# A change to a kernel

A Trainium2 kernel in Tile for eight cores. Each change is traced through the code before it is run; then its result is given, and at the end why.

## The inputs

From the reference program:

~~~python
D_MODEL = 1024
BATCH = 1
SEQ = 1024
DEPTH = 1
SSD_HEADS = 16
SSD_HEAD_DIM = 64
SSD_INNER = SSD_HEADS * SSD_HEAD_DIM
SSD_GROUPS = 2
SSD_STATE = 128
SSD_BC = SSD_GROUPS * SSD_STATE
SSD_CONV = 4
SSD_CONV_DIM = SSD_INNER + 2 * SSD_BC
SSD_CHUNK = 128
DT_MIN = 0.001
DT_MAX = 0.1
ATT_HEADS = 16
ATT_KV_HEADS = 4
ATT_HEAD_DIM = 64
ATT_INNER = ATT_HEADS * ATT_HEAD_DIM
IDX_HEADS = 8
IDX_DIM = 64
TOPK_MAX = 256
Q_BLOCK = 128
MIX_WIDTH = SSD_INNER + ATT_INNER
IN_SPLITS = (SSD_INNER, SSD_CONV_DIM, SSD_HEADS,
             ATT_INNER, ATT_KV_HEADS * ATT_HEAD_DIM, ATT_KV_HEADS * ATT_HEAD_DIM,
             IDX_HEADS * IDX_DIM, IDX_DIM, IDX_HEADS)
D_IN_PROJ = sum(IN_SPLITS)
D_FF = 2816
FFN_CONV = 3
LN_EPS = 1e-5
RMS_EPS = 1e-5
DEEPNORM_ALPHA = (2 * DEPTH) ** 0.25
DEEPNORM_BETA = (8 * DEPTH) ** -0.25
kernel_name = "hymba_ssd_dsa_convffn_deepnorm"
_first_inputs = setup_float32
_narrow_inputs = setup_float32
~~~

The reference program's inputs, by name, type and shape, before any split over the cores:

~~~text
x: bfloat16 [1, 1024, 1024]
w_in: bfloat16 [1, 1024, 4696]
ssd_conv_w: bfloat16 [1, 4, 1536]
ssd_conv_b: bfloat16 [1, 1536]
dt_bias: bfloat16 [1, 16]
a_log: bfloat16 [1, 16]
d_skip: bfloat16 [1, 16]
ssd_norm_g: bfloat16 [1, 1024]
idx_k_norm_g: bfloat16 [1, 64]
idx_k_norm_b: bfloat16 [1, 64]
w_out: bfloat16 [1, 2048, 1024]
ln1_g: bfloat16 [1, 1024]
ln1_b: bfloat16 [1, 1024]
ffn_w_up: bfloat16 [1, 1024, 5632]
ffn_conv_w: bfloat16 [1, 3, 5632]
ffn_conv_b: bfloat16 [1, 5632]
ffn_w_down: bfloat16 [1, 2816, 1024]
ln2_g: bfloat16 [1, 1024]
ln2_b: bfloat16 [1, 1024]
~~~

## The kernel

This version passes the check below. Parts that the changes do not touch are left out, as marked.

~~~python
import concourse.bass as bass
from concourse import mybir
from concourse.masks import make_identity
BF = mybir.dt.bfloat16
F32 = mybir.dt.float32
I8 = mybir.dt.int8
I16 = mybir.dt.int16
I32 = mybir.dt.int32
ALU = mybir.AluOpType
ACTF = mybir.ActivationFunctionType
AX = mybir.AxisListType
RG = [list(range(8))]
ALPHA = 2.0 ** 0.25
NEG = -1.0e30
INVIS = -1.875
INVIS_KEY = -0x3FF0
SC_SCALE = 2.0 ** -60
TOPK = 256
MASK8 = -128.0
DMA_DEPTH = 3
def input_shard_spec():
    return {"x": (None, ("core_a", "core_b", "hbm"), None)}
def kernel(tc, ins, outs):
    nc = tc.nc
    V, S, G, PE, SP = nc.vector, nc.scalar, nc.gpsimd, nc.tensor, nc.sync
# ... lines 26 to 33 left out
    with es:
        const = es.enter_context(tc.sbuf_pool(name="const", bufs=1))
# ... lines 36 to 40 left out
        def ps1(shape, dt=F32, tag="ps1"):
            return psA.tile(shape, dt, name=tag, tag=tag)
        def ps2(shape, dt=F32):
            return psB.tile(shape, dt, name="ps2", tag="ps2")
        def wslot(name="wslot"):
            return wpool.tile([128, 8192], BF, name=name, tag="wslot", bufs=8)
        def f4(name):
            return work.tile([128, 1024], F32, name=name, tag="f4", bufs=3)
        def b2(name, dt=BF):
            return work.tile([128, 1024], dt, name=name, tag="b2", bufs=5)
        class Carve:
            def __init__(self, t):
                self.t, self.o = t, 0
            def take(self, n):
                v = self.t[:, self.o:self.o + n]
                self.o += n
                assert self.o <= 8192
                return v
        ident = const.tile([128, 128], BF, name="ident")
# ... lines 60 to 62 left out
        def sync_after(i, trig):
            tc.add_manual_dep(
                i.ins, trig.ins.name,
                mybir.DependencyInfo(mybir.DependencyClass.Sync, mybir.DependencyReason.DATA),
                reason="bandwidth",
            )
        def order(i, prev):
            tc.add_manual_dep(
                i.ins, prev.ins.name,
                mybir.DependencyInfo(mybir.DependencyClass.NoSync, mybir.DependencyReason.DATA),
                reason="order",
            )
        wq_hist = []
        def wload(dst, src):
            i = SP.dma_start(out=dst, in_=src)
            if wq_hist:
                order(i, wq_hist[-1])
            if len(wq_hist) >= DMA_DEPTH:
                sync_after(i, wq_hist[-DMA_DEPTH])
            wq_hist.append(i)
            return i
        def kview(c0, n):
            return w_in[:, c0:c0 + n].rearrange("(k p) c -> p k c", p=128)
        wA = wslot("wA")[:].rearrange("p (k c) -> p k c", c=1024)
        xTall = wslot("xTall")[:].rearrange("p (r f) -> p r f", f=1024)
# ... lines 88 to 91 left out
        xr = const.tile([128, 1024], BF, name="xr")
# ... lines 93 to 95 left out
        SP.dma_start(out=wA[:, :, 512:1024], in_=kview(4112, 512))
        wload(wBC[:, 0:4, :], kview(2048, 512)[:, 0:4, :])
        pid = SP.partition_id()
        pr1 = const.tile([60, 128], BF, name="pr1")
        pr4 = const.tile([24, 128], BF, name="pr4")
        pr2 = const.tile([88, 128], BF, name="pr2")
        pr3 = const.tile([88, 128], BF, name="pr3")
        hb = const.tile([128, 4, 64], BF, name="hb")
        S.dma_start(out=hb[:, 1, :], in_=ins["idx_k_norm_g"][0].partition_broadcast(128))
        S.dma_start(out=hb[:, 2, :], in_=ins["idx_k_norm_b"][0].partition_broadcast(128))
        nhalf = const.tile([128, 1], F32, name="nhalf")
        V.memset(nhalf[:], -0.5)
        warm = work.tile([128, 1], F32, name="warm")
        def preload(func, prevs):
            i = S.activation(warm[:], nhalf[:], func)
            for p in prevs:
                order(i, p)
            return i
        i_pre = preload(ACTF.Exp, [])
        order(S.dma_start(out=pr1[0:48, :], in_=ins["ssd_conv_w"][0].rearrange("j (t p) -> (j t) p", p=128)), i_pre)
        S.dma_start(out=pr1[48:60, :], in_=ins["ssd_conv_b"][0].rearrange("(t p) -> t p", p=128))
        S.dma_start(out=hb[:, 0, 0:16], in_=ins["dt_bias"][0].partition_broadcast(128))
        S.dma_start(out=hb[:, 0, 16:32], in_=ins["a_log"][0].partition_broadcast(128))
        S.dma_start(out=hb[:, 0, 32:48], in_=ins["d_skip"][0].partition_broadcast(128))
        ones1 = const.tile([1, 128], F32, name="ones1")
        V.memset(ones1[:], 1.0)
        onesm = const.tile([128, 128], BF, name="onesm")
        V.memset(onesm[:], 1.0)
        onesf = const.tile([128, 128], F32, name="onesf")
        V.memset(onesf[:], 1.0)
        pidi = const.tile([1, 1], I32, name="pidi")
        vpid = V.partition_id()
        V.store(pidi[:], vpid)
        pidf1 = const.tile([1, 1], F32, name="pidf1")
# ... lines 130 to 132 left out
        pidf = const.tile([128, 1], F32, name="pidf")
        V.tensor_copy(pidf[:], p_pid[:])
        first = const.tile([128, 1], F32, name="first")
        V.tensor_scalar(out=first[:], in0=pidf[:], scalar1=0.5, scalar2=None, op0=ALU.is_ge)
        t128 = const.tile([128, 1], F32, name="t128")
        V.tensor_scalar(out=t128[:], in0=pidf[:], scalar1=128.0, scalar2=None, op0=ALU.mult)
        def rstd(dst, var_ap, scale, eps):
            tmp = work.tile([128, dst.shape[1]], F32, name="rstmp", tag="rstmp%d" % dst.shape[1])
            V.tensor_scalar(out=tmp[:], in0=var_ap, scalar1=scale, scalar2=eps, op0=ALU.mult, op1=ALU.add)
            G.tensor_tensor(out=dst, in0=tmp[:], in1=nhalf[:].to_broadcast([128, dst.shape[1]]), op=ALU.pow)
        def tcols(src, n, name, chained=False):
            p = ps1([128, n], BF)
            i_t = PE.transpose(p[:], src[0:n, :], ident[0:n, 0:n])
            if chained:
                chain(i_t)
            t = const.tile([128, n], F32, name=name)
            S.copy(t[:], p[:])
            return t
        xT = work.tile([128, 1040], BF, name="xT", tag="xt")[:, 0:1024]
        def keep_warm0(n, prev=None):
            p = ps1([128, 512], tag="px")
            for _ in range(n):
                i = PE.matmul(p[:], ident[:], ident[:].unsqueeze(1).to_broadcast([128, 4, 128]), start=True, stop=True)
                if prev is not None:
                    order(i, prev)
            return i
# ... lines 159 to 162 left out
        V.tensor_copy(xT[:, 512:1024], p_x[:, 4:8, :].rearrange("p a b -> p (a b)"))
        def xk(k):
            return xT[:, k * 128:(k + 1) * 128]
        ssd1 = Carve(wslot("ssd1"))
# ... lines 167 to 169 left out
        LT = LTf.rearrange("p (c l) -> p c l", l=128)
# ... lines 171 to 184 left out
        def allgather(dst, src):
            with tc.collective(replica_groups=RG, shared_outs=[dst], sems=1) as cc:
                (recv,) = cc.sems
                inc = cc.remote_dma_broadcast_einops(dst, src, remote_sem=recv, repeat="R p f -> S p R f")
                cc.wait_inc(recv, inc, acquire=[dst])
                return cc.last_trigger
        def alltoall(dst, src):
            with tc.collective(replica_groups=RG, shared_outs=[dst], sems=1) as cc:
                (recv,) = cc.sems
                inc = cc.remote_dma_broadcast_einops(dst, src, remote_sem=recv, rearrange="R p S f -> S p R f")
                trig = cc.last_trigger
                cc.wait_inc(recv, inc, acquire=[dst])
                return trig
        def exchange(pairs):
            with tc.collective(replica_groups=RG, shared_outs=[d for d, _ in pairs], sems=len(pairs)) as cc:
                incs = [cc.remote_dma_broadcast_einops(d, a, remote_sem=sm, rearrange="R p S f -> S p R f") for (d, a), sm in zip(pairs, cc.sems)]
                for (d, _), n, sm in zip(pairs, incs, cc.sems):
                    cc.wait_inc(sm, n, acquire=[d])
        p_ki = ps1([128, 72])
        for k in range(8):
            i_kim = PE.matmul(p_ki[:], xk(k), wKW[:, k, :], start=(k == 0), stop=(k == 7))
        wi = const.tile([128, 8], F32, name="wi")
        V.tensor_copy(wi[:], p_ki[:, 64:72])
        st = work.tile([128, 6], F32, name="st")
        mv = work.tile([128, 2], F32, name="mv")
        V.bn_stats(st[:], p_ki[:, 0:64])
        V.bn_aggr(mv[:], st[:])
        dsend = const.tile([128, 8, 4], BF, name="dsend")
        drecv = const.tile([128, 8, 4], BF, name="drecv")
# ... lines 214 to 217 left out
        rki = work.tile([128, 1], F32, name="rki")
        rstd(rki[:], mv[:, 1:2], 1.0, 1e-5)
        V.tensor_copy(dsend[:, :, 0:2], p_dt[:])
        V.tensor_tensor(out=dsend[:, :, 2:4], in0=p_dt[:], in1=dsend[:, :, 0:2], op=ALU.subtract)
        kin = work.tile([128, 64], F32, name="kin")
        V.tensor_scalar(out=kin[:], in0=p_ki[:, 0:64], scalar1=mv[:, 0:1], scalar2=rki[:], op0=ALU.subtract, op1=ALU.mult)
        V.tensor_tensor(out=kin[:], in0=kin[:], in1=hb[:, 1, :], op=ALU.mult)
        ki2 = work.tile([128, 2, 64], BF, name="ki2")
        V.tensor_tensor(out=ki2[:], in0=kin[:].unsqueeze(1).to_broadcast([128, 2, 64]),
                        in1=hb[:, 2, :].unsqueeze(1).to_broadcast([128, 2, 64]), op=ALU.add)
        p_kt = ps1([128, 128], BF)
        i_kt = PE.transpose(p_kt[:], ki2[:].rearrange("p a b -> p (a b)"), ident[:])
        ki_send = const.tile([128, 128], BF, name="ki_send")
        i_ki = V.tensor_copy(ki_send[:], p_kt[:])
        kiT = const.tile([128, 8, 128], BF, name="kiT", tag="t2a")
        early = work.tile([128, 4096], BF, name="early", tag="c8")
# ... lines 234 to 238 left out
        pcx = const.tile([128, 5], F32, name="pcx")
        G.tensor_copy(pcx[:].unsqueeze(2), pc1[:].rearrange("p (j t) -> p j t", t=12)[:, :, bass.ds(gp, 1)])
        with tc.collective(replica_groups=RG, shared_outs=[xTall, kiT[:], drecv[:]], sems=3) as cc:
            sem_x, sem_k, sem_d = cc.sems
            inc_k = cc.remote_dma_broadcast_einops(kiT[:], ki_send[:], remote_sem=sem_k, repeat="R p f -> S p R f")
            inc_d = cc.remote_dma_broadcast_einops(drecv[:], dsend[:], remote_sem=sem_d, rearrange="R p S f -> S p R f")
            inc_x = cc.remote_dma_broadcast_einops(xTall, xT, remote_sem=sem_x, repeat="R p f -> S p R f")
            trig_x = cc.last_trigger
            cc.wait_inc(sem_k, inc_k, acquire=[kiT[:]])
            cc.wait_inc(sem_d, inc_d, acquire=[drecv[:]])
            for i in list(range(4, 20)) + list(range(4)):
                j, t = i % 4, i // 4
                wcol = pc1[:, j * 12 + 7 + t:j * 12 + 8 + t] if t else pcx[:, j:j + 1]
                i_pool = G.tensor_scalar(out=dcv[:, i, :], in0=ident[:], scalar1=wcol, scalar2=1.0, op0=ALU.mult, op1=ALU.mult)
                order(i_pool, trig_x)
            wait_x = cc.wait_inc(sem_x, inc_x, acquire=[xTall])
            order(wait_x, i_pool)
        order(G.tensor_scalar(out=xTh[:, :, 0:3], in0=xTall[:, bass.ds(gprev, 1), :].rearrange("p o (k f) -> p (o k) f", f=128)[:, :, 125:128],
                              scalar1=first[:], scalar2=1.0, op0=ALU.mult, op1=ALU.mult), wait_x)
        dtx = work.tile([128, 8, 2], F32, name="dtx")
        order(G.tensor_tensor(out=dtx[:], in0=drecv[:, :, 0:2], in1=drecv[:, :, 2:4], op=ALU.add), wait_x)
        G.tensor_tensor(out=dtx[:], in0=dtx[:], in1=hb[:, 0, bass.ds(gp * 2, 2)].unsqueeze(1).to_broadcast([128, 8, 2]), op=ALU.add)
        dtx = dtx[:].rearrange("p c a -> p (c a)")
        dta = work.tile([128, 16], F32, name="dta")
        dtm = work.tile([128, 16], F32, name="dtm")
        alog = work.tile([128, 2], F32, name="alog")
        G.tensor_scalar(out=dta[:], in0=dtx, scalar1=0.0, scalar2=-2.0, op0=ALU.max, op1=ALU.mult)
        G.tensor_tensor(out=dta[:], in0=dta[:], in1=dtx, op=ALU.add)
        order(G.tensor_copy(alog[:], hb[:, 0, bass.ds(gp * 2 + 16, 2)]), wait_x)
        i_pool = G.tensor_scalar(out=dtm[:], in0=dtx, scalar1=0.0, scalar2=1.0, op0=ALU.max, op1=ALU.mult)
        def wslice(c0):
            t = wsm.take(1024).rearrange("p (k c) -> p k c", c=128)
            return t, wload(t, w_in[:, bass.ds(c0, 128)].rearrange("(k p) c -> p k c", p=128))
        V.memset(qiz, 0.0)
        p_qi = ps1([128, 4, 128], tag="px")
        for ct in range(4):
            for k in range(8):
                i_m = PE.matmul(p_qi[:, ct, :], wA[:, k, 512 + ct * 128:640 + ct * 128], xk(k), start=(k == 0), stop=(k == 7))
                if ct == 0 and k == 0:
                    order(i_m, i_kt)
        i_qz = S.copy(qiz[0:64, :, 0, :], p_qi[0:64])
        V.tensor_copy(qiz[64:128, :, 1, :], p_qi[64:128])
        sync_after(wload(wBC[:, 4:8, :], kview(2048, 512)[:, 4:8, :]), i_qz)
        wXS, _ = wslice(1024 + pid * 128)
        wload(wA[:, :, 0:512], kview(3600, 512))
        wQ, _ = wslice(2576 + pid * 128)
        wZ, _ = wslice(pid * 128)
        dg = b2("dg")
        for h in range(8):
            order(V.tensor_scalar(out=dg[:, h * 128:(h + 1) * 128], in0=ident[:], scalar1=wi[:, h:h + 1], scalar2=SC_SCALE, op0=ALU.mult, op1=ALU.mult), i_ki)
        order(V.tensor_scalar(out=cmask, in0=iot[:], scalar1=t128[:], scalar2=INVIS, op0=ALU.is_gt, op1=ALU.mult), i_ki)
        tri = const.tile([128, 128], F32, name="tri")
        i_tri = V.tensor_scalar(out=tri[:], in0=iot[:, 0:128], scalar1=0.0, scalar2=None, op0=ALU.is_ge)
        order(i_tri, i_ki)
        mneg = const.tile([128, 128], BF, name="mneg")
        order(V.tensor_scalar(out=mneg[:], in0=iot[:, 0:128], scalar1=0.0, scalar2=NEG, op0=ALU.is_lt, op1=ALU.mult), i_ki)
        sel = const.tile([48, 16], BF, name="sel")
        order(V.tensor_tensor(out=sel[:], in0=ident[0:48, 0:16], in1=ident[0:48, 16:32], op=ALU.add), i_ki)
        V.tensor_tensor(out=sel[:], in0=sel[:], in1=ident[0:48, 32:48], op=ALU.add)
        dD = const.tile([128, 2, 64], BF, name="dD")
        i_dD = V.tensor_tensor(out=dD[:], in0=ident[:].rearrange("p (a d) -> p a d", a=2),
                        in1=hb[:, 0, bass.ds(vpid * 2 + 32, 2)].unsqueeze(2).to_broadcast([128, 2, 64]), op=ALU.mult)
        dd_op = i_dD
        order(V.memset(pre[:, 0:3], 0.0), i_ki)
        bsend = xdt.rearrange("p (g s f) -> p g s f", g=2, f=128)
        csend = xw.rearrange("p (g s f) -> p g s f", g=2, f=128)
        ksend = Cpf[0:64, 0:1024].rearrange("p (s f) -> p s f", f=128)
        vsend = Cpf[:, 1024:1536].rearrange("p (s f) -> p s f", f=64)
        p_sc = ps2([128, 1024])
        kiTf = kiT[:].rearrange("p r f -> p (r f)")
        pe_last = i_m
        rl = {}
        def chain(i):
            nonlocal pe_last
            order(i, pe_last)
            pe_last = i
        i_ra = i_rv = None
        class Chained:
            def matmul(self, *a, **k):
                i = PE.matmul(*a, **k)
                chain(i)
                return i
            def transpose(self, *a, **k):
                i = PE.transpose(*a, **k)
                chain(i)
                return i
        PC = Chained()
        def idx_qk(h, hf):
            nonlocal i_ra, i_rv
            p_s = ps1([128, 512], tag="ps1" if h % 2 else "px")
            chain(PE.matmul(p_s[:], qiz[:, h // 2, h % 2, :], kiTf[:, hf * 512:(hf + 1) * 512], start=True, stop=True))
            rl[h, hf] = two.tile([128, 1024], BF, name="relu", tag="pT" if hf else "pr")
            if hf == 0:
                i_ra = S.activation(rl[h, hf][:, 0:512], p_s[:], ACTF.Relu)
            else:
                i_rv = V.tensor_scalar(out=rl[h, hf][:, 0:512], in0=p_s[:], scalar1=0.0, scalar2=None, op0=ALU.max)
# ... lines 335 to 345 left out
        V.tensor_tensor(out=scb[:], in0=p_sc[:], in1=cmask, op=ALU.add)
# ... lines 347 to 349 left out
        V.tensor_scalar(out=u[:], in0=raw, scalar1=-1.0, scalar2=-32768.0, op0=ALU.mult, op1=ALU.add)
        order(dd_op, V.tensor_tensor(out=key[:], in0=raw, in1=u[:], op=ALU.max))
        ta = work.tile([128, 1], F32, name="ta")
        cnt = work.tile([128, 1], F32, name="cnt")
        inc = work.tile([128, 1], F32, name="inc")
        junk = b2("junk")
        V.memset(ta[:], 0.0)
        with tc.high_priority():
# ... lines 358 to 361 left out
            need = work.tile([128, 1], F32, name="need")
            nv = work.tile([128, 1], F32, name="nv")
# ... lines 364 to 373 left out
            mb = const.tile([128, 1024], I8, name="mb")
            i_mb = V.tensor_scalar(out=mb[:], in0=k2[:], scalar1=ta[:], scalar2=MASK8, op0=ALU.is_le, op1=ALU.mult)
        xbcT = work.tile([128, 3, 1024], BF, name="xbcT", tag="t6")
# ... lines 377 to 383 left out
        ea_log = work.tile([128, 2], F32, name="ea_log")
# ... lines 385 to 388 left out
        dt = work.tile([128, 16], F32, name="dt")
        G.tensor_tensor(out=dt[:], in0=dtm[:], in1=dta[:], op=ALU.add)
        dtA = work.tile([128, 16], F32, name="dtA")
        G.tensor_tensor(out=dtA[:].rearrange("p (c a) -> p c a", a=2), in0=dt[:].rearrange("p (c a) -> p c a", a=2),
                        in1=ea_log[:].unsqueeze(1).to_broadcast([128, 8, 2]), op=ALU.mult)
        lnd = work.tile([128, 16], F32, name="lnd")
        G.tensor_scalar(out=lnd[:], in0=dt[:], scalar1=1e-30, scalar2=1.0, op0=ALU.max, op1=ALU.mult)
        i_ln = S.activation(lnd[:], lnd[:], ACTF.Ln)
        i_pre = preload(ACTF.Silu, [i_ln])
        def project(w, hf):
            p = ps1([128, 512])
            for k in range(8):
                PC.matmul(p[:], w[:, k, :], xTall[:, hf * 4:(hf + 1) * 4, k * 128:(k + 1) * 128], start=(k == 0), stop=(k == 7))
            return p
        def proj_xs(hf):
            p = project(wXS, hf)
            S.copy(pre[:, 3 + hf * 512:3 + (hf + 1) * 512], p[:])
        p_a = ps2([128, 2, 16])
        PC.matmul(p_a[:, 0, :], tri[:], dtA[:], start=True, stop=True)
        PC.matmul(p_a[:, 1, :], onesf[:], dtA[:], start=True, stop=True)
        acs = work.tile([128, 16], F32, name="acs")
        nacs = work.tile([128, 16], F32, name="nacs")
        V.tensor_copy(nacs[:], p_a[:, 0, :])
        dte = work.tile([128, 16], F32, name="dte")
        V.tensor_tensor(out=dte[:], in0=nacs[:], in1=p_a[:, 1, :], op=ALU.subtract)
        G.tensor_scalar(out=acs[:], in0=nacs[:], scalar1=-1.0, scalar2=1.0, op0=ALU.mult, op1=ALU.mult)
        acs3 = work.tile([128, 48], BF, name="acs3")
        rem = work.tile([128, 16], F32, name="rem")
        G.tensor_copy(acs3[:, 0:16], acs[:])
        G.tensor_tensor(out=rem[:], in0=acs[:], in1=acs3[:, 0:16], op=ALU.subtract)
        G.tensor_copy(acs3[:, 16:32], rem[:])
        G.tensor_tensor(out=acs3[:, 32:48], in0=rem[:], in1=acs3[:, 16:32], op=ALU.subtract)
        nacs2 = work.tile([128, 16], F32, name="nacs2")
        G.tensor_tensor(out=nacs2[:], in0=nacs[:], in1=lnd[:], op=ALU.add)
        proj_xs(0)
        for bi, dst in enumerate((bsend, csend)):
            p_cv = ps1([128, 2, 128], tag="px" if bi else "ps1")
            for g in range(2):
                t = bi * 2 + g
                for j in range(4):
                    PC.matmul(p_cv[:, g, :], dcv[:, 4 + t * 4 + j, :], bco[:, t, j:j + 128], start=(j == 0), stop=(j == 3))
            for g in range(2):
                t = bi * 2 + g
                i_bcs = S.activation(dst[:, g], p_cv[:, g, :].unsqueeze(1).to_broadcast([128, 4, 128]), ACTF.Silu, bias=pc1[:, 56 + t:57 + t])
                order(i_bcs, i_pre)
        acsT = work.tile([48, 128], BF, name="acsT")
        p_at = ps1([48, 128], BF, tag="px")
        PC.transpose(p_at[:], acs3[:], ident[:])
        V.tensor_copy(acsT[:], p_at[:])
        proj_xs(1)
        p_c0 = ps2([128, 1024])
        for hf in range(2):
            for j in range(4):
                PC.matmul(p_c0[:, hf * 512:(hf + 1) * 512], dcv[:, j, :], pre[:, j + hf * 512:j + hf * 512 + 512], start=(j == 0), stop=(j == 3))
        i_sx = S.activation(xbcT[:, 0, :], p_c0[:], ACTF.Silu, bias=pcx[:, 4:5])
        order(i_sx, i_bcs)
        p_k = ps1([128, 2, 128])
        for t in range(2):
            for k in range(8):
                PC.matmul(p_k[:, t, :], wA[:, k, t * 128:(t + 1) * 128], xk(k), start=(k == 0), stop=(k == 7))
        for t in range(2):
            for hh in range(2):
                S.copy(ksend[:, t * 4 + hh * 2:t * 4 + hh * 2 + 2, :], p_k[hh * 64:(hh + 1) * 64, t, :].unsqueeze(1).to_broadcast([64, 2, 128]))
        p_v = ps1([128, 4, 64], tag="px")
        for k in range(8):
            PC.matmul(p_v[:].rearrange("p a b -> p (a b)"), xk(k), wA[:, k, 256:512], start=(k == 0), stop=(k == 7))
        S.copy(vsend.rearrange("p (n s) f -> p n s f", s=2), p_v[:].unsqueeze(2).to_broadcast([128, 4, 2, 64]))
        kT = const.tile([128, 2, 1024], BF, name="kT")
        order(G.memset(kT[64:128, 0, :], 0.0), i_pool)
        order(G.memset(kT[0:64, 1, :], 0.0), i_pool)
        Vt = const.tile([128, 8, 66], BF, name="Vt")
        V.memset(Vt[:, :, 64:65], 1.0)
        exchange([(xbcT[:, 1, :].rearrange("p (r f) -> p r f", f=128), bsend.rearrange("p g s f -> p (g s) f")), (xbcT[:, 2, :].rearrange("p (r f) -> p r f", f=128), csend.rearrange("p g s f -> p (g s) f")), (kT[0:64, 0, :].rearrange("p (r f) -> p r f", f=128), ksend), (Vt[:, :, 0:64], vsend)])
        order(V.tensor_copy(kT[64:128, 1, :], kT[0:64, 0, :]), i_mb)
        order(S.activation(dte[:], dte[:], ACTF.Exp), i_sx)
        dtw = work.tile([128, 16], F32, name="dtw")
        G.tensor_tensor(out=dtw[:], in0=dte[:], in1=dt[:], op=ALU.mult)
        dec = work.tile([128, 16], F32, name="dec")
        order(S.activation(dec[:], p_a[:, 1, :], ACTF.Exp, scale=-1.0), i_sx)
        G.memset(dec[:, 0:2], 0.0)
        dec8 = f4("dec8")
        G.tensor_copy(dec8[:].rearrange("p (a d c) -> p a d c", a=2, c=8),
                      dec[:].rearrange("p (c a) -> p a c", a=2).unsqueeze(2).to_broadcast([128, 2, 64, 8]))
        qT = const.tile([128, 1024], BF, name="qT")
        def proj_q(hf):
            p = project(wQ, hf)
            S.activation(qT[:, hf * 512:(hf + 1) * 512], p[:], ACTF.Copy, scale=2.0 ** -64)
        exps = []
        def exps_c(a):
            for c4 in range(2):
                p_e = ps1([128, 4, 128], tag="px")
                for cc in range(4):
                    ca = (c4 * 4 + cc) * 2 + a
                    PC.matmul(p_e[:, cc, :], sel[:, ca:ca + 1].to_broadcast([48, 128]), acsT[:], start=True, stop=True)
                exps.append(S.activation(Ex[:, a, c4 * 512:(c4 + 1) * 512], p_e[:].rearrange("p a b -> p (a b)"), ACTF.Exp))
        def exps_l(q4):
            p_l = ps1([128, 4, 128], tag="px")
            PC.matmul(p_l[:], ident[:], mneg[:].unsqueeze(1).to_broadcast([128, 4, 128]), start=True, stop=False, skip_group_check=True)
            for hh in range(4):
                PC.matmul(p_l[:, hh, :], sel[:, q4 * 4 + hh:q4 * 4 + hh + 1].to_broadcast([48, 128]), acsT[:], start=False, stop=True, skip_group_check=True)
            for hh in range(4):
                h = q4 * 4 + hh
                exps.append(S.activation(LT[:, h, :], p_l[:, hh, :], ACTF.Exp, bias=nacs2[:, h:h + 1]))
        def rows(dst, t):
            p_t = ps1([128, 8, 128], BF, tag="px")
            for c in range(8):
                PC.transpose(p_t[:, c, :], xbcT[:, t, c * 128:(c + 1) * 128], ident[:])
            S.copy(dst, p_t[:].rearrange("p a b -> p (a b)"))
        def cb_rows(c4):
            p_cb = ps1([128, 4, 128], tag="px")
            for cc in range(4):
                sl = slice((c4 * 4 + cc) * 128, (c4 * 4 + cc + 1) * 128)
                PC.matmul(p_cb[:, cc, :], xbcT[:, 1, sl], xbcT[:, 2, sl], start=True, stop=True)
            S.copy(cbT[:, c4 * 4:(c4 + 1) * 4, :], p_cb[:])
        LT4 = LT.rearrange("p (c a) l -> p c a l", a=2)
        exps_c(0)
        rows(xrow, 0)
        exps_c(1)
        exps_l(0)
        exps_l(1)
        proj_q(0)
        exps_l(2)
        exps_l(3)
        proj_q(1)
        cb_rows(0)
        cb_rows(1)
        rows(brow, 1)
        G.tensor_tensor(out=xw.rearrange("p (h d) -> p h d", d=64), in0=xrow.rearrange("p (h d) -> p h d", d=64),
                        in1=dtw[:].unsqueeze(2).to_broadcast([128, 16, 64]), op=ALU.mult)
        for a in range(2):
            G.tensor_tensor(out=Cp[:, a, :], in0=Ex[:, a, :], in1=xbcT[:, 2, :], op=ALU.mult)
        for a in range(2):
            order(V.tensor_tensor(out=LT4[:, :, a, :], in0=LT4[:, :, a, :], in1=cbT, op=ALU.mult), i_mb)
        for a in range(2):
            p_st = ps1([128, 64, 8], tag="px")
            for c in range(8):
                PC.matmul(p_st[:, :, c], brow[:, c * 128:(c + 1) * 128], xw[:, c * 128 + a * 64:c * 128 + (a + 1) * 64], start=True, stop=True)
            i_m = V.tensor_tensor_scan(out=incl[:, a].rearrange("p d c -> p (d c)"), data0=dec8[:, a * 512:(a + 1) * 512],
                                       data1=p_st[:].rearrange("p d c -> p (d c)"), initial=0.0, op0=ALU.mult, op1=ALU.add)
            order(i_m, i_mb)
        zs = const.tile([128, 1024], BF, name="zs", tag="t2b")
        p_z = ps2([128, 1024])
        for hf in range(2):
            for k in range(8):
                PC.matmul(p_z[:, hf * 512:(hf + 1) * 512], wZ[:, k, :], xTall[:, hf * 4:(hf + 1) * 4, k * 128:(k + 1) * 128], start=(k == 0), stop=(k == 7))
        tz = f4("tz")
        order(S.activation(tz[:], p_z[:], ACTF.Tanh, scale=0.5), exps[-1])
        order(V.scalar_tensor_tensor(out=zs[:], in0=tz[:], scalar=1.0, in1=p_z[:], op0=ALU.add, op1=ALU.mult), i_mb)
        mall = work.tile([128, 8, 1024], I8, name="mall", tag="c8")
        trig_m = allgather(mall[:], mb[:])
        fcw = ins["ffn_conv_w"][0].rearrange("j (t p) -> (j t) p", p=128)
        SP.dma_start(out=pr4[0:8, :], in_=ins["ln1_g"][0].rearrange("(t p) -> t p", p=128))
        SP.dma_start(out=pr4[8:16, :], in_=ins["ln1_b"][0].rearrange("(t p) -> t p", p=128))
        SP.dma_start(out=pr4[16:24, :], in_=ins["ssd_norm_g"][0].rearrange("(t p) -> t p", p=128))
        SP.dma_start(out=pr2[:], in_=fcw[0:88, :])
        SP.dma_start(out=pr3[0:44, :], in_=fcw[88:132, :])
        SP.dma_start(out=pr3[44:88, :], in_=ins["ffn_conv_b"][0].rearrange("(t p) -> t p", p=128))
        wO = []
        for c in range(2):
            t = wslot()[:].rearrange("p (k c) -> p k c", c=1024)
            for k in range(0, 8, 2):
                wload(t[:, k:k + 2, :], w_out[(c * 8 + k) * 128:(c * 8 + k + 2) * 128, :].rearrange("(k p) c -> p k c", p=128))
            wO.append(t)
        wU, wD = [], []
        def load_up(c):
            nt = 4 if c < 5 else 2
            t = wslot()[:].rearrange("p (k f) -> p k f", f=1024)
            tv = t[:, :, 0:2 * nt * 128].rearrange("p k (b f) -> p k b f", b=2)
            src = w_up.rearrange("(k p) (b f) -> k p b f", p=128, b=2)
            for k in range(8):
                wload(tv[:, k], src[k, :, :, c * 512:c * 512 + nt * 128])
            wU.append(tv)
        def load_dn(c):
            n = 8 if c < 2 else 6
            t = wslot()[:].rearrange("p (k f) -> p k f", f=1024)
            for k in range(0, n, 2):
                wload(t[:, k:k + 2, :], w_dn[(c * 8 + k) * 128:(c * 8 + k + 2) * 128, :].rearrange("(k p) c -> p k c", p=128))
            wD.append(t)
        load_up(0)
        sync_after(wq_hist[-4], trig_m)
        load_up(1)
        load_up(2)
        load_dn(0)
        load_up(3)
        load_up(4)
        pc4 = tcols(pr4, 24, "pc4", True)
        pc2 = tcols(pr2, 88, "pc2", True)
        pc3 = tcols(pr3, 88, "pc3", True)
        rsum = work.tile([128, 16], F32, name="rsum")
        nmax = work.tile([128, 16], F32, name="nmax")
        yaT = work.tile([128, 8, 128], BF, name="yaT", tag="ys")
        items = [(j, a) for j in (2, 7, 3, 6, 4, 5, 1, 0) for a in range(2)]
        a_s, a_t, a_y = {}, {}, {}
        def att_scores(i):
            j, a = items[i]
            n = 128 * (j + 1)
            p_s = ps2([128, 1024])
            for h0 in range(0, n, 512):
                h1 = min(n, h0 + 512)
                PC.matmul(p_s[:, h0:h1], qT[:, j * 128:(j + 1) * 128], kT[:, a, h0:h1], start=True, stop=True)
            c = slice(j * 2 + a, j * 2 + a + 1)
            sm = f4("sm")
            V.tensor_tensor_reduce(out=sm[:, 0:n], in0=p_s[:, 0:n], in1=mall[:, j, 0:n], scale=-(2.0 ** 61), scalar=3.0e38,
                                   op0=ALU.add, op1=ALU.min, accum_out=nmax[:, c])
            pr = two.tile([128, 1024], BF, name="pr", tag="pr")
            S.activation(pr[:, 0:n], sm[:, 0:n], ACTF.Exp, bias=nmax[:, c], scale=-1.0)
            a_s[i] = pr
        def att_transpose(i):
            j, a = items[i]
            pr = a_s.pop(i)
            p_pt = ps1([128, 8, 128], BF, tag="px")
            for t in range(j + 1):
                PC.transpose(p_pt[:, t, :], pr[:, t * 128:(t + 1) * 128], ident[:])
            pT = two.tile([128, 8, 128], BF, name="pT", tag="pT")
            if a == 0:
                V.tensor_copy(pT[:, 0:j + 1, :], p_pt[:, 0:j + 1, :])
            else:
                S.copy(pT[:, 0:j + 1, :], p_pt[:, 0:j + 1, :])
            a_t[i] = pT
        def att_values(i):
            j, a = items[i]
            pT = a_t.pop(i)
            if a == 0:
                a_y[j] = ps1([128, 512])
            p_y = a_y[j][:, 0:132].rearrange("p (a d) -> p a d", a=2)
            for t in range(j + 1):
                PC.matmul(p_y[:, a, 0:65], pT[:, t, :], Vt[:, t, 0:65], start=(t == 0), stop=(t == j))
            if a == 1:
                V.reciprocal(rsum[:, j * 2:j * 2 + 2], p_y[:, :, 64])
                ya = two.tile([128, 2, 64], BF, name="ya", tag="ya")
                V.tensor_tensor(out=ya[:], in0=p_y[:, :, 0:64], in1=rsum[:, j * 2:j * 2 + 2].unsqueeze(2).to_broadcast([128, 2, 64]), op=ALU.mult)
                a_y[j] = (a_y[j], ya)
        def att_out(i):
            j, a = items[i]
            if a == 0:
                return None
            pb, ya = a_y.pop(j)
            p_yt = pb[:, 256:320].bitcast(BF)
            PC.transpose(p_yt, ya[:].rearrange("p a d -> p (a d)"), ident[:])
            return S.copy(yaT[:, j, :], p_yt)
        n_it = len(items)
        att_scores(0)
        att_scores(1)
        ysend = work.tile([128, 1024], BF, name="ysend", tag="ys")
        for hf in range(2):
            p_y = ps1([128, 512])
            PC.matmul(p_y[:], dD[:].rearrange("p a d -> p (a d)"), xbcT[:, 0, hf * 512:(hf + 1) * 512], start=True, stop=False, skip_group_check=True)
            for cc in range(4):
                c = hf * 4 + cc
                sl = slice(cc * 128, (cc + 1) * 128)
                for a in range(2):
                    ps = slice(a * 64, (a + 1) * 64)
                    PC.matmul(p_y[ps, sl], xrow[:, c * 128 + a * 64:c * 128 + (a + 1) * 64], LT[:, c * 2 + a, :], start=False, stop=True, skip_group_check=True)
                    if c:
                        PC.matmul(p_y[ps, sl], incl[:, a, :, c - 1], Cp[:, a, c * 128:(c + 1) * 128], start=False, stop=True, skip_group_check=True)
            V.scalar_tensor_tensor(out=ysend[:, hf * 512:(hf + 1) * 512], in0=p_y[:], scalar=0.5, in1=zs[:, hf * 512:(hf + 1) * 512], op0=ALU.mult, op1=ALU.mult)
        yrS = const.tile([128, 8, 128], BF, name="yrS", tag="t2a")
        alltoall(yrS[:], ysend[:].rearrange("p (s f) -> p s f", s=8))
        sq = b2("sq")
        G.tensor_tensor(out=sq[:], in0=yrS[:].rearrange("p r f -> p (r f)"), in1=yrS[:].rearrange("p r f -> p (r f)"), op=ALU.mult)
        gT = b2("gT")
        G.tensor_tensor(out=gT[:].rearrange("p (r f) -> p r f", r=8), in0=yrS[:], in1=pc4[:, 16:24].unsqueeze(2).to_broadcast([128, 8, 128]), op=ALU.mult)
        rgb = work.tile([128, 2, 128], F32, name="rgb")
        def ssd_norm():
            p_q = ps1([128, 258])
            for g in range(2):
                for t in range(4):
                    PC.matmul(p_q[:, 256 + g:257 + g], sq[:, (g * 4 + t) * 128:(g * 4 + t + 1) * 128], onesm[:, 0:1], start=(t == 0), stop=(t == 3))
            rg = work.tile([128, 2], F32, name="rg")
            rg2 = work.tile([128, 4], BF, name="rg2")
            rstd(rg[:], p_q[:, 256:258], 1.0 / 512, 1e-5)
            G.tensor_copy(rg2[:, 0:2], rg[:])
            G.tensor_tensor(out=rg2[:, 2:4], in0=rg[:], in1=rg2[:, 0:2], op=ALU.subtract)
            return p_q, rg2
        def ssd_scale(p_q, rg2):
            for g in range(2):
                for h in range(2):
                    PC.matmul(p_q[:, g * 128:(g + 1) * 128], rg2[:, h * 2 + g:h * 2 + g + 1].to_broadcast([128, 128]), ident[:], start=(h == 0), stop=(h == 1))
            S.copy(rgb[:], p_q[:, 0:256].rearrange("p (g f) -> p g f", g=2))
            G.tensor_tensor(out=gT[:].rearrange("p (g r f) -> p g r f", g=2, f=128), in0=gT[:].rearrange("p (g r f) -> p g r f", g=2, f=128),
                            in1=rgb[:].unsqueeze(2).to_broadcast([128, 2, 4, 128]), op=ALU.mult)
        for i in range(n_it + 3):
            if i + 2 < n_it:
                att_scores(i + 2)
            if i < n_it:
                att_transpose(i)
            if i >= 2 and 0 <= i - 2 < n_it:
                i_ya = att_out(i - 2)
            if 0 <= i - 1 < n_it:
                att_values(i - 1)
            if i == 6:
                p_qr = ssd_norm()
            if i == 7:
                ssd_scale(*p_qr)
        preload(ACTF.Silu, [i_ya])
        def keep_warm(n):
            p = ps1([128, 512])
            for _ in range(n):
                PC.matmul(p[:], ident[:], wO[1][:, 0, 0:512], start=True, stop=True)
        p_m = [ps2([128, 512]) for _ in range(2)]
        for hf in range(2):
            for t in range(8):
                PC.matmul(p_m[hf][:], gT[:, t * 128:(t + 1) * 128], wO[0][:, t, hf * 512:(hf + 1) * 512], start=(t == 0), stop=False, skip_group_check=True)
        yrA = const.tile([128, 8, 128], BF, name="yrA", tag="t2b")
        trig_a = alltoall(yrA[:], yaT[:])
        load_dn(1)
        sync_after(wq_hist[-4], trig_a)
        load_up(5)
        load_dn(2)
        lnb = work.tile([128, 4, 1024], BF, name="lnb", tag="c8")
        for i, nm in enumerate(("ln1_g", "ln1_b", "ln2_g", "ln2_b")):
            wload(lnb[:, i, :], ins[nm][0].partition_broadcast(128))
        r1 = work.tile([128, 1024], F32, name="r1", tag="r1")
        st2 = work.tile([128, 2, 6], F32, name="st2")
        mv2 = work.tile([128, 2], F32, name="mv2")
        for hf in range(2):
            sl = slice(hf * 512, (hf + 1) * 512)
            for t in range(8):
                PC.matmul(p_m[hf][:], yrA[:, t, :], wO[1][:, t, sl], start=False, stop=(t == 7), skip_group_check=True)
            V.scalar_tensor_tensor(out=r1[:, sl], in0=xr[:, sl], scalar=ALPHA, in1=p_m[hf][:], op0=ALU.mult, op1=ALU.add)
            V.bn_stats(st2[:, hf, :], r1[:, sl])
        V.bn_aggr(mv2[:], st2[:].rearrange("p a b -> p (a b)"))
        rs1 = work.tile([128, 1], F32, name="rs1")
        rstd(rs1[:], mv2[:, 1:2], 1.0, 1e-5)
        zn = b2("zn")
        for hf in range(2):
# ... lines 715 to 717 left out
        hT = work.tile([128, 8, 130], BF, name="hT", tag="xt")
        for hf in range(2):
            p_ht = ps1([128, 4, 128], BF, tag="px" if hf else "ps1")
            for tt in range(4):
                t = hf * 4 + tt
                PC.transpose(p_ht[:, tt, :], zn[:, t * 128:(t + 1) * 128], ident[:])
            for tt in range(4):
                t = hf * 4 + tt
                if hf:
                    V.tensor_scalar(out=hT[:, t, 2:130], in0=p_ht[:, tt, :], scalar1=pc4[:, t:t + 1], scalar2=pc4[:, 8 + t:9 + t], op0=ALU.mult, op1=ALU.add)
                else:
                    i_hT = S.activation(hT[:, t, 2:130], p_ht[:, tt, :], ACTF.Identity, scale=pc4[:, t:t + 1], bias=pc4[:, 8 + t:9 + t])
        hsend = work.tile([128, 16], BF, name="hsend")
        V.tensor_copy(hsend[:].rearrange("p (a b) -> p a b", b=2), hT[:, :, 128:130])
        hall = work.tile([128, 8, 16], BF, name="hall")
        allgather(hall[:], hsend[:])
        prevcore = (vpid + 7) % 8
        V.tensor_scalar(out=hT[:, :, 0:2], in0=hall[:, bass.ds(prevcore, 1), :].rearrange("p o (a b) -> p (o a) b", b=2),
                        scalar1=first[:], scalar2=None, op0=ALU.mult)
        hrow = f4("hrow")
        G.tensor_tensor(out=hrow[:], in0=zn[:], in1=lnb[:, 0, :], op=ALU.mult)
        G.tensor_tensor(out=hrow[:], in0=hrow[:], in1=lnb[:, 1, :], op=ALU.add)
        r2 = r1
        aT = work.tile([128, 22, 128], BF, name="aT", tag="t6")
        p_f = [ps2([128, 512]) for _ in range(2)]
        def cw(j, t):
            i = j * 44 + t
            return pc2[:, i:i + 1] if i < 88 else pc3[:, i - 88:i - 87]
        def down(i, hf):
            PE.matmul(p_f[hf][:], aT[:, i, :], wD[i // 8][:, i % 8, hf * 512:(hf + 1) * 512], start=(i == 0), stop=(i == 21))
        p_us = {}
        def conv_gate(i):
            p_u = p_us[i]
            ub = two.tile([128, 2, 128], F32, name="ub", tag="ub")
            for bb in range(2):
                t = bb * 22 + i
                S.activation(ub[:, bb, :], p_u[:, bb, 2:130], ACTF.Identity, scale=cw(2, t), bias=pc3[:, 44 + t:45 + t])
                V.scalar_tensor_tensor(out=ub[:, bb, :], in0=p_u[:, bb, 1:129], scalar=cw(1, t), in1=ub[:, bb, :], op0=ALU.mult, op1=ALU.add)
                V.scalar_tensor_tensor(out=ub[:, bb, :], in0=p_u[:, bb, 0:128], scalar=cw(0, t), in1=ub[:, bb, :], op0=ALU.mult, op1=ALU.add)
            sg = two.tile([128, 128], F32, name="sg", tag="sg")
            S.activation(sg[:], ub[:, 0, :], ACTF.Silu)
            G.tensor_tensor(out=aT[:, i, :], in0=sg[:], in1=ub[:, 1, :], op=ALU.mult)
# ... lines 760 to 780 left out
        for hf in range(2):
            for i in range(18, 22):
                down(i, hf)
        st3 = work.tile([128, 2, 6], F32, name="st3")
        mv3 = work.tile([128, 2], F32, name="mv3")
        for hf in range(2):
# ... lines 787 to 790 left out
        rs2 = work.tile([128, 1], F32, name="rs2")
        rstd(rs2[:], mv3[:, 1:2], 1.0, 1e-5)
        zo = b2("zo")
        for hf in range(2):
            sl = slice(hf * 512, (hf + 1) * 512)
            V.scalar_tensor_tensor(out=r2[:, sl], in0=r2[:, sl], scalar=mv3[:, 0:1], in1=lnb[:, 2, sl], op0=ALU.subtract, op1=ALU.mult)
        for hf in range(2):
# ... lines 798 to 801 left out
        SP.dma_start(out=out[0].rearrange("(r p) f -> p r f", r=8), in_=every)
~~~

## The check

Each version is built for the chip and then run in the instruction-level simulator with its race detector on. The run must end, and the outputs must be finite and agree with the reference within bounds. A version can fail by a data race, a semaphore race, a deadlock, NaN or inf, wrong values, a read of memory that it has not written, or a refusal by the build. The simulator fills memory that was never written with NaN and refuses most reads of bytes that still belong to an earlier tile. Tile gives a tile its slot at its first write; tiles of one tag take their slots in the order in which the code first writes them, while other ready work may be reordered; a deadlock over slots is found when the kernel is built. The race detector takes semaphore waits and drains, with what follows from them, as order. Queue order serves between TensorE's matmuls and transposes, except in the row-tile case below; on another engine it does not order a compute instruction's write after an earlier compute instruction's read, whatever the distance. It also counts as data races, when nothing orders them, two engines on one PSUM bank and 32-partition quadrant, reads included; two matmuls from different row tiles of one tiling mode into one bank and quadrant; and two Pool instructions in which different Q7 cores both read or both write the same 16 partitions, the cores being counted from each operand's start partition. A wait on an engine's compute instruction covers its earlier compute instructions. Most reads of SBUF or PSUM bytes last written under another tensor's name are refused, padding included.

## Change 1, to the kernel above

~~~diff
--- before.py
+++ after.py
@@ -442,24 +442,6 @@
                 PC.matmul(p_c0[:, hf * 512:(hf + 1) * 512], dcv[:, j, :], pre[:, j + hf * 512:j + hf * 512 + 512], start=(j == 0), stop=(j == 3))
         i_sx = S.activation(xbcT[:, 0, :], p_c0[:], ACTF.Silu, bias=pcx[:, 4:5])
         order(i_sx, i_bcs)
-        p_k = ps1([128, 2, 128])
-        for t in range(2):
-            for k in range(8):
-                PC.matmul(p_k[:, t, :], wA[:, k, t * 128:(t + 1) * 128], xk(k), start=(k == 0), stop=(k == 7))
-        for t in range(2):
-            for hh in range(2):
-                S.copy(ksend[:, t * 4 + hh * 2:t * 4 + hh * 2 + 2, :], p_k[hh * 64:(hh + 1) * 64, t, :].unsqueeze(1).to_broadcast([64, 2, 128]))
-        p_v = ps1([128, 4, 64], tag="px")
-        for k in range(8):
-            PC.matmul(p_v[:].rearrange("p a b -> p (a b)"), xk(k), wA[:, k, 256:512], start=(k == 0), stop=(k == 7))
-        S.copy(vsend.rearrange("p (n s) f -> p n s f", s=2), p_v[:].unsqueeze(2).to_broadcast([128, 4, 2, 64]))
-        kT = const.tile([128, 2, 1024], BF, name="kT")
-        order(G.memset(kT[64:128, 0, :], 0.0), i_pool)
-        order(G.memset(kT[0:64, 1, :], 0.0), i_pool)
-        Vt = const.tile([128, 8, 66], BF, name="Vt")
-        V.memset(Vt[:, :, 64:65], 1.0)
-        exchange([(xbcT[:, 1, :].rearrange("p (r f) -> p r f", f=128), bsend.rearrange("p g s f -> p (g s) f")), (xbcT[:, 2, :].rearrange("p (r f) -> p r f", f=128), csend.rearrange("p g s f -> p (g s) f")), (kT[0:64, 0, :].rearrange("p (r f) -> p r f", f=128), ksend), (Vt[:, :, 0:64], vsend)])
-        order(V.tensor_copy(kT[64:128, 1, :], kT[0:64, 0, :]), i_mb)
         order(S.activation(dte[:], dte[:], ACTF.Exp), i_sx)
         dtw = work.tile([128, 16], F32, name="dtw")
         G.tensor_tensor(out=dtw[:], in0=dte[:], in1=dt[:], op=ALU.mult)
@@ -502,17 +484,48 @@
             S.copy(cbT[:, c4 * 4:(c4 + 1) * 4, :], p_cb[:])
         LT4 = LT.rearrange("p (c a) l -> p c a l", a=2)
         exps_c(0)
+        zs = const.tile([128, 1024], BF, name="zs", tag="t2b")
+        p_z = ps2([128, 1024])
+        def proj_z(hf):
+            for k in range(8):
+                PC.matmul(p_z[:, hf * 512:(hf + 1) * 512], wZ[:, k, :], xTall[:, hf * 4:(hf + 1) * 4, k * 128:(k + 1) * 128], start=(k == 0), stop=(k == 7))
+        proj_z(0)
         rows(xrow, 0)
         exps_c(1)
+        proj_z(1)
         exps_l(0)
         exps_l(1)
+        p_k = ps1([128, 2, 128])
+        for t in range(2):
+            for k in range(8):
+                PC.matmul(p_k[:, t, :], wA[:, k, t * 128:(t + 1) * 128], xk(k), start=(k == 0), stop=(k == 7))
+        for t in range(2):
+            for hh in range(2):
+                S.copy(ksend[:, t * 4 + hh * 2:t * 4 + hh * 2 + 2, :], p_k[hh * 64:(hh + 1) * 64, t, :].unsqueeze(1).to_broadcast([64, 2, 128]))
+        p_v = ps1([128, 4, 64], tag="px")
+        for k in range(8):
+            PC.matmul(p_v[:].rearrange("p a b -> p (a b)"), xk(k), wA[:, k, 256:512], start=(k == 0), stop=(k == 7))
+        S.copy(vsend.rearrange("p (n s) f -> p n s f", s=2), p_v[:].unsqueeze(2).to_broadcast([128, 4, 2, 64]))
+        kT = const.tile([128, 2, 1024], BF, name="kT")
+        order(G.memset(kT[64:128, 0, :], 0.0), i_pool)
+        order(G.memset(kT[0:64, 1, :], 0.0), i_pool)
+        Vt = const.tile([128, 8, 66], BF, name="Vt")
+        V.memset(Vt[:, :, 64:65], 1.0)
+        exchange([(xbcT[:, 1, :].rearrange("p (r f) -> p r f", f=128), bsend.rearrange("p g s f -> p (g s) f")), (xbcT[:, 2, :].rearrange("p (r f) -> p r f", f=128), csend.rearrange("p g s f -> p (g s) f")), (kT[0:64, 0, :].rearrange("p (r f) -> p r f", f=128), ksend), (Vt[:, :, 0:64], vsend)])
+        order(V.tensor_copy(kT[64:128, 1, :], kT[0:64, 0, :]), i_mb)
         proj_q(0)
         exps_l(2)
         exps_l(3)
         proj_q(1)
+        tz = f4("tz")
+        S.activation(tz[:], p_z[:], ACTF.Tanh, scale=0.5)
+        order(V.scalar_tensor_tensor(out=zs[:], in0=tz[:], scalar=1.0, in1=p_z[:], op0=ALU.add, op1=ALU.mult), i_mb)
         cb_rows(0)
         cb_rows(1)
         rows(brow, 1)
+        pc4 = tcols(pr4, 24, "pc4", True)
+        pc2 = tcols(pr2, 88, "pc2", True)
+        pc3 = tcols(pr3, 88, "pc3", True)
         G.tensor_tensor(out=xw.rearrange("p (h d) -> p h d", d=64), in0=xrow.rearrange("p (h d) -> p h d", d=64),
                         in1=dtw[:].unsqueeze(2).to_broadcast([128, 16, 64]), op=ALU.mult)
         for a in range(2):
@@ -526,14 +539,6 @@
             i_m = V.tensor_tensor_scan(out=incl[:, a].rearrange("p d c -> p (d c)"), data0=dec8[:, a * 512:(a + 1) * 512],
                                        data1=p_st[:].rearrange("p d c -> p (d c)"), initial=0.0, op0=ALU.mult, op1=ALU.add)
             order(i_m, i_mb)
-        zs = const.tile([128, 1024], BF, name="zs", tag="t2b")
-        p_z = ps2([128, 1024])
-        for hf in range(2):
-            for k in range(8):
-                PC.matmul(p_z[:, hf * 512:(hf + 1) * 512], wZ[:, k, :], xTall[:, hf * 4:(hf + 1) * 4, k * 128:(k + 1) * 128], start=(k == 0), stop=(k == 7))
-        tz = f4("tz")
-        order(S.activation(tz[:], p_z[:], ACTF.Tanh, scale=0.5), exps[-1])
-        order(V.scalar_tensor_tensor(out=zs[:], in0=tz[:], scalar=1.0, in1=p_z[:], op0=ALU.add, op1=ALU.mult), i_mb)
         mall = work.tile([128, 8, 1024], I8, name="mall", tag="c8")
         trig_m = allgather(mall[:], mb[:])
         fcw = ins["ffn_conv_w"][0].rearrange("j (t p) -> (j t) p", p=128)
@@ -571,14 +576,11 @@
         load_dn(0)
         load_up(3)
         load_up(4)
-        pc4 = tcols(pr4, 24, "pc4", True)
-        pc2 = tcols(pr2, 88, "pc2", True)
-        pc3 = tcols(pr3, 88, "pc3", True)
         rsum = work.tile([128, 16], F32, name="rsum")
         nmax = work.tile([128, 16], F32, name="nmax")
         yaT = work.tile([128, 8, 128], BF, name="yaT", tag="ys")
         items = [(j, a) for j in (2, 7, 3, 6, 4, 5, 1, 0) for a in range(2)]
-        a_s, a_t, a_y = {}, {}, {}
+        a_m, a_s, a_t, a_y, a_p = {}, {}, {}, {}, {}
         def att_scores(i):
             j, a = items[i]
             n = 128 * (j + 1)
@@ -588,7 +590,7 @@
                 PC.matmul(p_s[:, h0:h1], qT[:, j * 128:(j + 1) * 128], kT[:, a, h0:h1], start=True, stop=True)
             c = slice(j * 2 + a, j * 2 + a + 1)
             sm = f4("sm")
-            V.tensor_tensor_reduce(out=sm[:, 0:n], in0=p_s[:, 0:n], in1=mall[:, j, 0:n], scale=-(2.0 ** 61), scalar=3.0e38,
+            a_m[i] = V.tensor_tensor_reduce(out=sm[:, 0:n], in0=p_s[:, 0:n], in1=mall[:, j, 0:n], scale=-(2.0 ** 61), scalar=3.0e38,
                                    op0=ALU.add, op1=ALU.min, accum_out=nmax[:, c])
             pr = two.tile([128, 1024], BF, name="pr", tag="pr")
             S.activation(pr[:, 0:n], sm[:, 0:n], ACTF.Exp, bias=nmax[:, c], scale=-1.0)
@@ -608,22 +610,22 @@
         def att_values(i):
             j, a = items[i]
             pT = a_t.pop(i)
-            if a == 0:
-                a_y[j] = ps1([128, 512])
-            p_y = a_y[j][:, 0:132].rearrange("p (a d) -> p a d", a=2)
+            o = (i // 2) % 2 * 196
+            if i % 4 == 0:
+                a_p[0] = ps1([128, 512])
+            p_y = a_p[0][:, o:o + 132].rearrange("p (a d) -> p a d", a=2)
             for t in range(j + 1):
                 PC.matmul(p_y[:, a, 0:65], pT[:, t, :], Vt[:, t, 0:65], start=(t == 0), stop=(t == j))
             if a == 1:
                 V.reciprocal(rsum[:, j * 2:j * 2 + 2], p_y[:, :, 64])
                 ya = two.tile([128, 2, 64], BF, name="ya", tag="ya")
                 V.tensor_tensor(out=ya[:], in0=p_y[:, :, 0:64], in1=rsum[:, j * 2:j * 2 + 2].unsqueeze(2).to_broadcast([128, 2, 64]), op=ALU.mult)
-                a_y[j] = (a_y[j], ya)
+                a_y[j] = (a_p[0][:, o + 132:o + 196].bitcast(BF), ya)
         def att_out(i):
             j, a = items[i]
             if a == 0:
                 return None
-            pb, ya = a_y.pop(j)
-            p_yt = pb[:, 256:320].bitcast(BF)
+            p_yt, ya = a_y.pop(j)
             PC.transpose(p_yt, ya[:].rearrange("p a d -> p (a d)"), ident[:])
             return S.copy(yaT[:, j, :], p_yt)
         n_it = len(items)
@@ -641,7 +643,8 @@
                     PC.matmul(p_y[ps, sl], xrow[:, c * 128 + a * 64:c * 128 + (a + 1) * 64], LT[:, c * 2 + a, :], start=False, stop=True, skip_group_check=True)
                     if c:
                         PC.matmul(p_y[ps, sl], incl[:, a, :, c - 1], Cp[:, a, c * 128:(c + 1) * 128], start=False, stop=True, skip_group_check=True)
-            V.scalar_tensor_tensor(out=ysend[:, hf * 512:(hf + 1) * 512], in0=p_y[:], scalar=0.5, in1=zs[:, hf * 512:(hf + 1) * 512], op0=ALU.mult, op1=ALU.mult)
+            i_ys = V.scalar_tensor_tensor(out=ysend[:, hf * 512:(hf + 1) * 512], in0=p_y[:], scalar=0.5, in1=zs[:, hf * 512:(hf + 1) * 512], op0=ALU.mult, op1=ALU.mult)
+            order(i_ys, a_m[1])
         yrS = const.tile([128, 8, 128], BF, name="yrS", tag="t2a")
         alltoall(yrS[:], ysend[:].rearrange("p (s f) -> p s f", s=8))
         sq = b2("sq")
@@ -667,6 +670,15 @@
             S.copy(rgb[:], p_q[:, 0:256].rearrange("p (g f) -> p g f", g=2))
             G.tensor_tensor(out=gT[:].rearrange("p (g r f) -> p g r f", g=2, f=128), in0=gT[:].rearrange("p (g r f) -> p g r f", g=2, f=128),
                             in1=rgb[:].unsqueeze(2).to_broadcast([128, 2, 4, 128]), op=ALU.mult)
+        p_m = []
+        def ssd_out(n):
+            for _ in range(n):
+                hf, t = divmod(o_n[0], 8)
+                if t == 0:
+                    p_m.append(ps2([128, 512]))
+                PC.matmul(p_m[hf][:], gT[:, t * 128:(t + 1) * 128], wO[0][:, t, hf * 512:(hf + 1) * 512], start=(t == 0), stop=False, skip_group_check=True)
+                o_n[0] += 1
+        o_n = [0]
         for i in range(n_it + 3):
             if i + 2 < n_it:
                 att_scores(i + 2)
@@ -678,6 +690,8 @@
                 att_values(i - 1)
             if i == 6:
                 p_qr = ssd_norm()
+            if i in (16, 17):
+                ssd_out(2)
             if i == 7:
                 ssd_scale(*p_qr)
         preload(ACTF.Silu, [i_ya])
@@ -685,10 +699,7 @@
             p = ps1([128, 512])
             for _ in range(n):
                 PC.matmul(p[:], ident[:], wO[1][:, 0, 0:512], start=True, stop=True)
-        p_m = [ps2([128, 512]) for _ in range(2)]
-        for hf in range(2):
-            for t in range(8):
-                PC.matmul(p_m[hf][:], gT[:, t * 128:(t + 1) * 128], wO[0][:, t, hf * 512:(hf + 1) * 512], start=(t == 0), stop=False, skip_group_check=True)
+        ssd_out(16 - o_n[0])
         yrA = const.tile([128, 8, 128], BF, name="yrA", tag="t2b")
         trig_a = alltoall(yrA[:], yaT[:])
         load_dn(1)
~~~

### Trace

1. The hunks in order.
 - Hunk 1 (old 442-461) takes out `p_k`, `p_v`, `kT`, `Vt`, their sends, the `exchange` and the copy to `kT[64:128, 1]`. Tags ps1 and px.
 - Hunk 2 puts `proj_z(0)` after `exps_c(0)`, `proj_z(1)` after `exps_c(1)`, the removed block after `exps_l(1)`, `tz`/`zs` after `proj_q(1)`, and the three `tcols` calls (`pr4`, `pr2`, `pr3`) after `rows(brow, 1)`. Tags ps2, t2b, f4, ps1.
 - Hunk 3 removes the old `zs`/`p_z`/`tz` block before `mall`.
 - Hunk 4 removes the three `tcols` calls after `load_up(4)`; adds `a_m`, `a_p`.
 - Hunk 5 records the mask instruction in `a_m[i]`.
 - Hunk 6 packs two query blocks into one ps1 bank at offsets 0 and 196.
 - Hunk 7 orders `i_ys` after `a_m[1]`.
 - Hunks 8 to 10 issue the first half of the output projection through `ssd_out`, four of 16 matmuls at trips 16 and 17.

2. The moved exchange. Does anything between the old and new place read exchanged data? `exps_c` reads `sel` and `acsT`; `rows(xrow, 0)` reads `xbcT[:, 0]`, which `i_sx` writes locally; `exps_l` reads `mneg`, `acsT`, `nacs2`. The first readers of exchanged parts are `cb_rows(0)` (`xbcT` 1 and 2), `rows(brow, 1)` and `att_scores` (`kT`), all after the new place. The sends: `csend` is a view of `xw`, overwritten by `G.tensor_tensor(out=xw...)`, which still follows. `ksend` lies in `Cpf`; the `Cp` products also still follow. The four pairs and increments are unchanged. The carving of `Cp` is left out, but nothing printed writes these names in between.

3. The earlier `p_z`. A ps2 tile [128, 1024] F32 is 4096 bytes, two banks. First writes in the tag go `p_a`, `p_c0`, `p_z`, then the score tiles. Could `proj_z(0)` wait on something queued behind it on TensorE? `p_a` is last read by `dec` (`S.activation(dec[:], p_a[:, 1, :]...)`), which waits on `i_sx`; `p_c0` is last read by `i_sx`. Both readers depend only on matmuls already issued. `wZ` and `xTall` are loaded earlier. `tz` reads both halves after both groups, and `zs` follows `i_mb`, which does not depend on these matmuls. Dropping `order(..., exps[-1])` loses a placement only: `tz` shares no data with `exps`. No cycle.

4. The moved `tcols`. The function does `PE.transpose(p[:], src[0:n, :], ident[0:n, 0:n])`, with n = 24, 88, 88. The tiles come from `pr4 = const.tile([24, 128], ...)`, and likewise `pr2`, `pr3`, [88, 128]. Who fills them before the transposes at the new place? The printed writers are `SP.dma_start(out=pr4[0:8, :], ...)`, `pr4[8:16]`, `pr4[16:24]`, `pr2[:]`, `pr3[0:44]`, `pr3[44:88]`. These stand after `trig_m = allgather(mall[:], mb[:])` and the `fcw` line. Did the diff move them? Hunk 3 ends with the `fcw` line as context, old line 541 or so, at offset +5 for the following text; hunk 4 starts at old 571, new 576, the same +5. So the six loads between them stay in place, below the `mall` gather.

5. The order in the new text is therefore: `rows(brow, 1)`, transpose of `pr4`, `pr2`, `pr3`, the `xw` and `Cp` products, the two scans, `mall`, `allgather`, then the loads. Does a dependency put the loads first anyway? Tile derives dependencies in the order traced: a read creates an edge from writers already seen. None has been seen for `pr4`; the later load becomes a write after this read, so the edge runs the wrong way. Only `chain(i_t)` is added, which ties the transpose to the previous TensorE instruction and not to a load. Compare `pr1`: its two DMAs are written well ahead. Nothing printed before the new place writes a byte of `pr4`, `pr2` or `pr3`. The first transpose thus reads 24 partitions of 256 bytes with no contents, on every schedule, and the tile has not even been given its slot by a first write. `pc4`, `pc2`, `pc3` would hold this data, and `gT`, `hT` and `conv_gate` use them.

6. The packed attention bank. Offsets: `p_y` 0:132 and `p_yt` 132:196 as 64 F32 = 128 BF; the second pair 196:328 and 328:392, below 512. Does a transpose, which clears the bank's bits, hit an open group? Trip i=3: `att_out(1)` transposes, then `att_values(2)` starts its group and ends it within the call; at i=5 `att_out(3)` precedes `att_values(4)`, which takes a new tile. Each group closes before the next begins, so cleared bits change no data, as the Trainium skill's PSUM page states that only bits are cleared. ScalarE reading `p_yt` while TensorE writes the other pair is one tensor and one bank, which Tile serializes. Last trip: item 15 uses the tile made at item 12; `att_out(15)` at i=17.

7. ps1 pressure: `ssd_norm` at i=6 takes a ps1 tile while the tile of items 4-7 is live until i=9. The old code also had one live then (`att_out(5)` came at i=7 after `ssd_norm` at i=6), so the tag has two slots at least. `p_qr` is finished at i=7, before `att_values(8)` at i=9. No cycle.

8. `ssd_out`: `o_n` is set before the loop. Trips 16 and 17 issue t=0..3 of half 0; `ssd_out(12)` does t=4..7 and then half 1. `att_scores(15)` at i=13 is the last score tile, so its slots free. `gT` was scaled at i=7. Start only at t=0 of each own tile; the later `yrA` matmuls continue it.

9. `order(i_ys, a_m[1])`: both on VectorE; `att_scores(1)` has already run in the text, so the entry exists, and it needs `mall`, not `ysend`. No cycle.

10. Ranking. Only step 4 to 5 is a fault, and it holds on every schedule: transposes of `pr4`, `pr2`, `pr3` precede the only loads of those tiles. It shows at the first of these reads, ahead of any NaN reaching an output. A build that stops on the unallocated tile would be the same fault met sooner; a slot wait with the write behind the read is a lesser possibility. The forecast is a read of memory never written.

Verdict before the run: it reads memory that it has not written, or goes out of bounds (chance of passing: 3 in 100).

### Result

The version produced NaN or inf.

~~~text
concourse.bass_interp.WorkerFailure: Worker process crashed during simulation: 1 (exit code 1), 2 (exit code 1), 3 (exit code 1), 4 (exit code 1), 5 (exit code 1), 6 (exit code 1), 7 (exit code 1), 8 (exit code 1)
Worker 1 raised bass_rust.NonfiniteError: ps1_804 has 3072 nan elements, 100%
(The other workers' errors are in this exception's `raised`, and on stderr.)
~~~

## Trying a fix

Steps 4 and 5 found it: `pr4` is transposed before its three loads. `ps1_804` with 3072 NaN elements, 100%, fits `p` of the first moved `tcols`, 128 x 24. The six loads must precede all three calls, since `pr2` and `pr3` have the same slip.

~~~diff
--- before.py
+++ after.py
@@ -524,4 +524,11 @@
         cb_rows(1)
         rows(brow, 1)
+        fcw = ins["ffn_conv_w"][0].rearrange("j (t p) -> (j t) p", p=128)
+        SP.dma_start(out=pr4[0:8, :], in_=ins["ln1_g"][0].rearrange("(t p) -> t p", p=128))
+        SP.dma_start(out=pr4[8:16, :], in_=ins["ln1_b"][0].rearrange("(t p) -> t p", p=128))
+        SP.dma_start(out=pr4[16:24, :], in_=ins["ssd_norm_g"][0].rearrange("(t p) -> t p", p=128))
+        SP.dma_start(out=pr2[:], in_=fcw[0:88, :])
+        SP.dma_start(out=pr3[0:44, :], in_=fcw[88:132, :])
+        SP.dma_start(out=pr3[44:88, :], in_=ins["ffn_conv_b"][0].rearrange("(t p) -> t p", p=128))
         pc4 = tcols(pr4, 24, "pc4", True)
         pc2 = tcols(pr2, 88, "pc2", True)
@@ -542,11 +549,4 @@
         mall = work.tile([128, 8, 1024], I8, name="mall", tag="c8")
         trig_m = allgather(mall[:], mb[:])
-        fcw = ins["ffn_conv_w"][0].rearrange("j (t p) -> (j t) p", p=128)
-        SP.dma_start(out=pr4[0:8, :], in_=ins["ln1_g"][0].rearrange("(t p) -> t p", p=128))
-        SP.dma_start(out=pr4[8:16, :], in_=ins["ln1_b"][0].rearrange("(t p) -> t p", p=128))
-        SP.dma_start(out=pr4[16:24, :], in_=ins["ssd_norm_g"][0].rearrange("(t p) -> t p", p=128))
-        SP.dma_start(out=pr2[:], in_=fcw[0:88, :])
-        SP.dma_start(out=pr3[0:44, :], in_=fcw[88:132, :])
-        SP.dma_start(out=pr3[44:88, :], in_=ins["ffn_conv_b"][0].rearrange("(t p) -> t p", p=128))
         wO = []
         for c in range(2):
~~~

Each transpose now follows the writers of all its rows: 24 in `pr4`, 88 in `pr2`, and 44 plus 44 in `pr3`, so Tile makes it wait for those loads. The six loads need nothing computed and no new space, and stay outside `wq_hist`. The remaining risk is a second fault hidden by the early NaN, in the earlier `zs` slot, the moved exchange or the packed attention bank; this seems less likely than a pass. Chance of passing: 77 in 100.

The patched version passed the check.

The run bears out the cause and the simulator check passes; the patched version was not run on a chip. The patch cures the fault: each transpose now has its writers traced ahead of it, and nothing of the change is given up. By the code the loads could also stand right after `wZ, _ = wslice(pid * 128)`. No run tested a hunk alone.

## Why change 1 failed

The rule that decides the case is Tile's: a read gets no edge from a writer traced after it, and `chain(i_t)` orders only TensorE work. Before the change the `tcols` calls stood after `load_up(4)`, below all six loads, and that alone protected them.

On a chip the harm is real, by the code, though not run: `S.copy(t[:], p[:])` keeps whatever SBUF held, and `gT`, `hT` and `conv_gate` use it. The NaN is the checker's.

The trace in hindsight. The verdict was right about the fault; it surfaced as NaN in the transpose output, not as a refused read. Steps 4 and 5 decided it.

Step 3 is false in "First writes in the tag go `p_a`, `p_c0`, `p_z`": `p_sc = ps2([128, 1024])` comes earlier. Step 4 is off in "old line 541 or so": the hunk of 14 lines from 526 ends at 539. Step 1's "old 442-461" is off too: that hunk covers 442 to 465, and the lines it takes out are 445 to 462. Its tags for hunk 2 leave out px, which `p_v` takes. Step 2 is false in naming `att_scores` as the first reader of `kT`: `V.tensor_copy(kT[64:128, 1, :], kT[0:64, 0, :])` reads it earlier, but it moves with the exchange and still follows it.

The result settles step 10's doubt: the build accepted the tiles. The patched version keeps the early `proj_z`, the moved exchange, the packed attention bank and `ssd_out`, so together they pass in the simulator.

To carry over. When a change moves a reader of a tile upward, or its writer downward, find every DMA or instruction that fills the bytes read and check that it still stands earlier in the traced code, since Tile does not make a read wait for a writer traced after it.
